# A change to a kernel

A Trainium2 kernel in raw Bass. Each change is traced through the code before it is run; then its result is given, and at the end why.

## The inputs

From the reference program:

~~~python
D_MODEL = 1024
BATCH = 1
SEQ = 512
DEPTH = 2
GRID_W = 64
CTX_LEN = 256
N_MIXERS = 4
MIX_DIFF, MIX_GMLP, MIX_NATTEN, MIX_FOURIER = 0, 1, 2, 3
CTX_READERS = (MIX_DIFF, MIX_NATTEN)
EPS = 1e-6
NEG_INF = -1e30
ROPE_BASE = 10000.0
DA_HEADS = 8
DA_HEAD_DIM = 64
DA_V_DIM = 2 * DA_HEAD_DIM
DA_WIDTH = DA_HEADS * DA_V_DIM
DA_Q_BLOCK = 128
GM_CHUNK = 128
GM_GROUPS = 8
GM_WIDTH = 2 * D_MODEL
GM_GROUP_DIM = GM_WIDTH // GM_GROUPS
NA_HEADS = 16
NA_HEAD_DIM = D_MODEL // NA_HEADS
NA_WIDTH = NA_HEADS * NA_HEAD_DIM
NA_WIN_R = 8
NA_WIN_C = 16
NA_COL_BLOCK = 16
NA_COL_BAND = 2 * NA_COL_BLOCK
FN_GROUPS = 4
N_EXPERTS = 16
EXPERT_DIM = D_MODEL
EC_CAPACITY_FACTOR = 2
kernel_name = 'hybrid_diffusion_trunk'
_drawn_inputs = setup_inputs
def setup_inputs(seed: int = 0) -> dict:
    key = jax.random.key(seed)
    keys = iter(jax.random.split(key, 40))
    def nrm(shape, scale):
        return jax.random.normal(next(keys), shape, jnp.float32) * scale
    def gain(shape):
        return 1.0 + nrm(shape, 0.02)
    n_a, n_b, n_c, n_d = [len(range(kind, DEPTH, N_MIXERS)) for kind in range(N_MIXERS)]
    d = D_MODEL
    return {
        'x': nrm((BATCH, SEQ, d), 1.0),
        'c': nrm((BATCH, d), 1.0),
        'ctx': nrm((BATCH, CTX_LEN, d), 1.0),
        'c_ctx': nrm((d,), 1.0),
        'ada_w': nrm((DEPTH, d, 6 * d), 0.5 * d ** -0.5),
        'ada_b': nrm((DEPTH, 6 * d), 0.01),
        'mixer_norm_g': gain((DEPTH, d)),
        'moe_norm_g': gain((DEPTH, d)),
        'router_w': nrm((DEPTH, d, N_EXPERTS), d ** -0.5),
        'moe_w_gate': nrm((DEPTH, N_EXPERTS, d, EXPERT_DIM), d ** -0.5),
        'moe_w_up': nrm((DEPTH, N_EXPERTS, d, EXPERT_DIM), d ** -0.5),
        'moe_w_down': nrm((DEPTH, N_EXPERTS, EXPERT_DIM, d), EXPERT_DIM ** -0.5),
        'da_w_in': nrm((n_a, d, 3 * DA_WIDTH), d ** -0.5),
        'da_lambda_q1': nrm((n_a, DA_HEAD_DIM), 0.1),
        'da_lambda_k1': nrm((n_a, DA_HEAD_DIM), 0.1),
        'da_lambda_q2': nrm((n_a, DA_HEAD_DIM), 0.1),
        'da_lambda_k2': nrm((n_a, DA_HEAD_DIM), 0.1),
        'da_subln_g': gain((n_a, DA_V_DIM)),
        'da_w_out': nrm((n_a, DA_WIDTH, d), DA_WIDTH ** -0.5),
        'gm_w_in': nrm((n_b, d, 2 * GM_WIDTH), d ** -0.5),
        'gm_v_g': gain((n_b, GM_WIDTH)),
        'gm_w_s': nrm((n_b, GM_GROUPS, GM_CHUNK, GM_CHUNK), GM_CHUNK ** -0.5),
        'gm_b_s': 1.0 + nrm((n_b, GM_GROUPS, GM_CHUNK), 0.02),
        'gm_w_out': nrm((n_b, GM_WIDTH, d), GM_WIDTH ** -0.5),
        'na_w_in': nrm((n_c, d, 3 * NA_WIDTH), d ** -0.5),
        'na_rpb': nrm((n_c, NA_HEADS, 2 * NA_WIN_R - 1, 2 * NA_WIN_C - 1), 0.1),
        'na_w_out': nrm((n_c, NA_WIDTH, d), NA_WIDTH ** -0.5),
        'fn_w_out': nrm((n_d, d, d), d ** -0.5),
        'final_norm_g': gain((d,)),
    }
def setup_inputs(seed=0):
    import zlib
    import numpy as np
    out = dict(_drawn_inputs(seed))
    spreads = {}
    factors = {'ada_b': 3.028,
     'mixer_norm_g': 6.823,
     'moe_norm_g': 6.159,
     'da_lambda_q1': 6.556,
     'da_lambda_k1': 8.0,
     'da_lambda_q2': 6.363,
     'da_lambda_k2': 8.0,
     'da_subln_g': 8.0,
     'gm_v_g': 8.0,
     'gm_b_s': 8.0,
     'final_norm_g': 2.719}
    for name, (base, spread) in spreads.items():
        noise = np.random.default_rng([zlib.crc32(name.encode()), seed]).standard_normal(out[name].shape)
        drawn = base * np.exp(spread * noise) if base else spread * noise
        out[name] = jnp.asarray(drawn.astype(out[name].dtype))
    for name, factor in factors.items():
        out[name] = (out[name] * factor).astype(out[name].dtype)
    return out
~~~

## The kernel

This version passes the check below. Parts that the changes do not touch are left out, as marked.

~~~python
from contextlib import ExitStack
import numpy as np
import concourse.bass as bass
from concourse import mybir
F32 = mybir.dt.float32
F32R = mybir.dt.float32r
BF16 = mybir.dt.bfloat16
I32 = mybir.dt.int32
ALU = mybir.AluOpType
ACT = mybir.ActivationFunctionType
AX = mybir.AxisListType
P = 128
D = 1024
DT = D // P
SEQ = 512
TT = SEQ // P
CTX = 256
CT = CTX // P
KEYS = CTX + SEQ
KT = KEYS // P
GRID_W = 64
EPS = 1e-6
HEADS = 8
HD = 64
# ... lines 25 to 28 left out
NE = 16
CAP = 64
KB = 1024
R_C, R_CC, R_MIX, R_MOE, R_FIN, R_SUB, R_VG, R_N = 0, 8, 16, 32, 48, 56, 57, 73
def rope_tables():
# ... lines 34 to 36 left out
    rows, cols = (t // GRID_W).astype(np.float32), (t % GRID_W).astype(np.float32)
# ... lines 38 to 44 left out
def shape_constants():
    cos, sin = rope_tables()
    ident = np.eye(P, dtype=np.float32)
# ... lines 48 to 51 left out
def build(nc, ctx, t, out):
    base = 16512
# ... lines 54 to 56 left out
    def small(name, shape, dt=F32):
        a = nc.alloc_sbuf_tensor_at(name, shape, dt, offset=base + cursor[0])
        size = int(np.prod(shape[1:])) * (2 if dt == BF16 else 4)
        cursor[0] += (size + 31) // 32 * 32
        assert cursor[0] <= 26 * KB
        return a
    def sem(name):
        return ctx.enter_context(nc.semaphore(name))
    XT = at("XT", 0, [P, DT, SEQ])
    ident = small("ident", [P, P])
# ... lines 67 to 70 left out
    ones_b = small("ones_b", [P, P], BF16)
    CT1 = small("CT1", [P, R_N])
    CT2 = small("CT2", [P, 96])
    silu_c = small("silu_c", [P, DT, 32])
    MOD = small("MOD", [P, 2, 48])
    MODC = small("MODC", [P, 16])
    coef = small("coef", [P, 5, DT])
    rw = small("rw", [P, 2, DT, NE])
    lam4 = at("lam4", 120, [P, 4, HD])
    shift_rw = small("shift_rw", [P, DT, NE])
    const_lg = small("const_lg", [P, NE])
    lam_s = small("lam_s", [P, 4])
    neg_lam = small("neg_lam", [P, 1])
    subg = small("subg", [P, 1])
# ... lines 85 to 90 stand in the diff
    row_ratio = small("row_ratio", [P, 2, 2])
    sum_all = small("sum_all", [P, HEADS * TT])
    AFF = small("AFF", [P, TT, NE])
    PM = small("PM", [P, TT, NE])
    MB = small("MB", [P, TT, NE], BF16)
    LG = small("LG", [P, TT, NE])
    st4 = small("st4", [P, 2, TT])
    aff_c = small("aff_c", [P, 2])
    M8 = small("M8", [NE, 8])
    vsq = small("vsq", [P, TT, 4])
    XR = at("XR", 58, [P, TT, D])
    CR = at("CR", 74, [P, CT, D])
    CXT = at("CXT", 82, [P, DT, CTX])
# ... lines 104 to 121 left out
    QF = at("QF", 58, [P, HEADS, SEQ])
    KF = at("KF", 74, [P, HEADS, KEYS])
    VF = at("VF", 98, [P, KT, D])
    COS = at("COS", 198, [P, SEQ])
    SIN = at("SIN", 200, [P, SEQ])
    QT = at("QT", 202, [P, KEYS])
# ... lines 128 to 133 left out
    AT = [at(f"AT{i}", 150 + 3 * i, [P, KT, P]) for i in range(2)]
    E = [at(f"E{i}", 162 + 6 * i, [P, 2, KEYS]) for i in range(4)]
    OSQ = [at(f"OSQ{i}", 156 + 0.5 * i, [P, P]) for i in range(2)]
    VB = [at(f"VB{i}", (46, 157)[i], [P, KT, P]) for i in range(2)]
    OF = at("OF", 26, [P, HEADS, SEQ])
    DGA = [at("DGA0", 42, [P, TT, P]), at("DGA1", 44, [P, TT, P])]
# ... lines 140 to 155 left out
    OH = at("OH", 178, [P, TT, P])
# ... lines 157 to 160 left out
    YS = at("YS", 188, [P, D])
    YH = at("YH", 192, [P, D], F32R)
    YL = at("YL", 196, [P, D], F32R)
# ... lines 164 to 183 left out
    FG = at("FG", 26, [P, DT, SEQ])
    FO = at("FO", 42, [P, TT, D])
    FSQ = at("FSQ", 58, [P, DT, SEQ])
    ROWF = at("ROWF", 74, [P, SEQ])
    bank = [ctx.enter_context(nc.psum_tensor(f"bank{i}", [P, 512], F32)) for i in range(2)]
    sc_a = ctx.enter_context(nc.psum_tensor("sc_a", [P, 1536], F32))
    sc_b = ctx.enter_context(nc.psum_tensor("sc_b", [P, 1536], F32))
    SCP = [sc_a, sc_b]
    PB = [bank[0][:, :], bank[1][:, :]] + [s[:, 512 * i:512 * i + 512] for s in SCP for i in range(3)]
# ... lines 193 to 209 left out
    s_dve = sem("vector_chain")
# ... lines 211 to 241 left out
        def link(self, ins):
            ins.then_inc(self.s, 1)
            self.n = self.n + 1
            self.eng.wait_ge(self.s, self.n)
    HEAD_PIECES = 16
    STEP = []
    for n, extra in enumerate((3, 3, 3, 3, 4, 0)):
        STEP.append(("w", n // 2, n % 2))
        done = sum(kind == "a" for kind, _, _ in STEP)
# ... lines 251 to 254 left out
        src = t[name] if len(t[name].shape) == 1 else t[name].rearrange("a n -> (a n)")
        rows = src.rearrange("(r p) -> r p", p=P)
# ... lines 257 to 285 left out
    def pe_spread(pe, done, dg, acc, n):
        for i in range(n):
            mm = nc.tensor.matmul(acc[:, i * P:(i + 1) * P], ones[:, :], dg[:, i, :], start=True, stop=True)
        mm.then_inc(done, 1)
    def rsqrt(ch, sums, n, scale):
        v, y, a = nv[:, 0:n], ny[:, 0:n], na[:, 0:n]
        ch.link(nc.vector.tensor_scalar(v, sums, scale, EPS, ALU.mult, ALU.add))
        ch.link(nc.vector.tensor_scalar(y.bitcast(I32), v.bitcast(I32), 1, None, ALU.logical_shift_right))
        ch.link(nc.vector.tensor_scalar(y.bitcast(I32), y.bitcast(I32), -1.0, float(0x5F3759DF), ALU.mult, ALU.add))
        for _ in range(3):
            ch.link(nc.vector.tensor_tensor(a, y, y, ALU.mult))
            ch.link(nc.vector.scalar_tensor_tensor(a, a, -0.5, v, ALU.mult, ALU.mult))
            ch.link(nc.vector.scalar_tensor_tensor(y, a, 1.5, y, ALU.add, ALU.mult))
    def diagonal(dg, n, done, first=0):
# ... lines 300 to 303 left out
    def act_squares(act, N, src, sq, tokens, ready=None):
# ... lines 305 to 334 left out
    def pe_ada(pe, piece, m, landed, bank_=PB[7]):
# ... lines 336 to 341 left out
    def pe_ada_columns(pe, n, bank_=PB[7]):
# ... lines 343 to 423 left out
        for dst, src in SMALL_LOADS:
# ... lines 425 to 467 left out
    def dve_modulation(dst, r, bias, bank_=PB[7]):
        src = bank_.rearrange("p (b g r) -> p g b r", b=4, g=4)[:, :, :, r]
# ... lines 470 to 473 left out
    def dve_head(dve, ch):
# ... lines 475 to 478 left out
        for n in range(12):
            dve.wait_ge(s_xtT, n + 1)
            dst = XT[:, n, :] if n < 8 else CXT[:, 2 * (n - 8):2 * (n - 8) + 2, :].rearrange("p a n -> p (a n)")
# ... lines 482 to 493 left out
        for N, src, u, b in ((nx, XT, U0, 0), (nc_, CXT, UC0, 3)):
# ... lines 495 to 505 left out
        for N, u, n, c0, B in ((nx, U0, 0, CTX, MOD[:, 0, :]), (nc_, UC0, 1, 0, MODC[:, :])):
            for d in range(DT + 1):
# ... lines 508 to 514 left out
                if d > 0:
                    dve.wait_ge(*N("hi", d))
                    nc.vector.tensor_tensor(H0l[:, d - 1, c], u[:, d - 1, :], H0h[:, d - 1, c], ALU.subtract).then_inc(
                        N["lo"], 1)
    def dve_projections(dve):
        with dve.Fori(0, 2) as body:
            for step in range(2):
                for r in range(4):
# ... lines 523 to 528 left out
                    if kind == 0:
                        dst = QF[:, head, :].rearrange("p a n -> p (a n)")
                    else:
                        dst = KF[:, head, CTX:].rearrange("p a n -> p (a n)")
                        nc.vector.tensor_scalar(KF[:, head, 0:CTX].rearrange("p a n -> p (a n)"), QT[:, 0:CTX], 1.0, None,
                                                ALU.mult)
                    nc.vector.tensor_tensor(dst, lat, COS[:, :], ALU.mult).then_inc(s_cos, 1)
# ... lines 536 to 538 left out
                    nc.vector.tensor_tensor(dst, dst, RT[:, :], ALU.add).then_inc(s_rope, 1)
                dve.wait_ge(s_pw, body * 12 + (step * 6 + 8))
                for i, b in enumerate((6, 0, 1)):
                    dst = VF[:, 2 * i:2 * i + 2, bass.ds(body * 512 + step * 256, 256)]
                    nc.vector.tensor_scalar(dst, PB[b].rearrange("p (a n) -> p a n", a=2), 1.0, None, ALU.mult).then_inc(
# ... lines 544 to 546 left out
                dst = MOD[:, bass.ds(body, 1), c:c + 16].rearrange("p a n -> p (a n)")
                dve_modulation(dst, 0, CT2[:, bass.ds(body * 48 + c, 16)]).then_inc(s_mod, 1)
# ... lines 549 to 558 left out
    def pool_projections(pool):
        def lo(body, k):
            pool.wait_ge(s_hi, body * 12 + (k + 1))
            nc.gpsimd.tensor_tensor(st0l[k % 2][:, :, :], raww[k % RW_][:, :, :], st0h[k % 2][:, :, :],
                                    ALU.subtract).then_inc(s_lo, 1)
# ... lines 564 to 588 left out
    s_pv = sem("tile_times_v_ready")
    s_osq = sem("tile_output_copied")
    s_sub = sem("tile_squares_summed")
    PROJ_ADA = HEAD_PIECES + 64
    PROJ_PW = 2 + 24
    PV0 = 256
    SUMS0 = 384
    SLOTS = HEADS * TT
    def over_heads(eng, slot):
# ... lines 598 to 600 left out
        with eng.Fori(1, HEADS // 2 - 1) as body:
# ... lines 602 to 604 left out
        for h in range(2):
            for qt in range(TT):
                slot(HEADS - 2, h, qt)
        for qt in range(TT):
            slot(HEADS, 0, qt)
    def due(base, h, qt, late):
        if not isinstance(base, int):
            return True
        s = (base + h) * TT + qt - late
# ... lines 614 to 619 stand in the diff
        pe.wait_ge(s_mod, 5)
# ... lines 621 to 626 stand in the diff
                    pe.wait_ge(s_qkl, base * 3 + (3 * h + 3))
                if due(base, h, qt, 2):
                    pe.wait_ge(s_exp, s - 1)
                S = SCP[qt % 2]
                q = slice(qt * P, qt * P + P)
# ... lines 632 to 637 left out
            if due(base, h, qt, 3):
                pe.wait_ge(s_at, s * 2 - 4)
            if due(base, h, qt, 4):
                pe.wait_ge(s_osq, s - 3)
            if due(base, h, qt, 2):
# ... lines 643 to 654 stand in the diff
                if qt == 3:
# ... lines 656 to 662 stand in the diff
    def act_attention(act):
        act.wait_ge(s_pw, PROJ_PW)
# ... lines 665 to 670 stand in the diff
                act.wait_ge(s_tra, s - 1)
                src = PB[0].rearrange("p (a n) -> p a n", a=4)
                nc.scalar.activation(AT[qt % 2][:, 0:4, :], src, ACT.Copy).then_inc(s_at, 1)
            if due(base, h, qt, 0):
                if due(base, h, qt, 4):
                    act.wait_ge(s_trb, s - 3)
                act.wait_ge(s_bias, s + 1)
                for j in range(2):
                    ins = nc.scalar.activation(E[qt][:, j, :], SCP[qt % 2][:, j * KEYS:(j + 1) * KEYS], ACT.Exp,
                                               bias=row_bias[:, qt % 2, j:j + 1], scale=HD ** -0.5,
                                               accum_out=row_sum[:, qt % 2, j:j + 1])
                ins.then_inc(s_exp, 1)
            if due(base, h, qt, 3):
                if due(base, h, qt, 5):
                    act.wait_ge(s_sub, s - 4)
# ... lines 686 to 698 stand in the diff
        k = KF[:, head, :].rearrange("p a n -> p (a n)")
        steps = ((Qh[b][0:HD, 0, :], q[0:HD, :]), (Qh[b][HD:P, 1, :], q[HD:P, :]), (Kh[b][:, :], k))
        for n in parts:
            nc.vector.tensor_scalar(*steps[n], 1.0, None, ALU.mult).then_inc(s_qkh, 1)
    def dve_attention(dve):
        dve.wait_ge(s_rope, 1 + 16)
        dve.wait_ge(s_pw, PROJ_PW)
        dve_split_hi(slice(0, 1), 0, range(3))
        for i in range(2):
            for q in (Qh, Ql):
                nc.vector.memset(q[i][HD:P, 0, :].bitcast(F32), 0.0)
                ins = nc.vector.memset(q[i][0:HD, 1, :].bitcast(F32), 0.0)
            ins.then_inc(s_zero, 1)
        def slot(base, h, qt):
# ... lines 713 to 715 left out
            if live:
# ... lines 717 to 720 left out
                dve.wait_ge(s_rat, s * 3 - 1 if begun(base, h, qt, 1) else 1)
                nc.vector.tensor_scalar(row_bias[:, par, :], row_max[:, :], -HD ** -0.5, None, ALU.mult).then_inc(
                    s_bias, 1)
            if due(base, h, qt, 1):
# ... lines 725 to 729 left out
                dst = sum_all[:, bass.ds(s - 1, 1)]
                nc.vector.tensor_scalar(dst, row_sum[:, par, 0:1], 1.0, None, ALU.mult)
                nc.vector.reciprocal(row_ratio[:, par, 0:1], row_sum[:, par, 1:2]).then_inc(s_rat, 1)
# ... lines 733 to 742 left out
    def pool_attention(pool):
# ... lines 744 to 746 left out
        def lo(head, count, b):
            q = QF[:, head, :].rearrange("p a n -> p (a n)")
            k = KF[:, head, :].rearrange("p a n -> p (a n)")
            for n, (dst, src, hi) in enumerate(((Ql[b][0:HD, 0, :], q[0:HD, :], Qh[b][0:HD, 0, :]),
                                                (Ql[b][HD:P, 1, :], q[HD:P, :], Qh[b][HD:P, 1, :]),
                                                (Kl[b][:, :], k, Kh[b][:, :]))):
                pool.wait_ge(s_qkh, count + (n + 1))
                if n > 0:
                    pool.wait_ge(s_qkl, count + n)
                nc.gpsimd.tensor_tensor(dst, src, hi, ALU.subtract).then_inc(s_qkl, 1)
            pool.wait_ge(s_qkl, count + 3)
        def v_of_head(b, columns, count):
            nc.gpsimd.tensor_copy(VB[b][:, :, :], VF[:, :, columns]).then_inc(s_vb, 1)
            pool.wait_ge(s_vb, count)
# ... lines 761 to 776 left out
    s_dga = sem("head_factors_on_diagonal")
    s_osp = sem("head_factors_spread")
    s_on = sem("head_output_normed")
# ... lines 780 to 782 left out
    def split_piece(act, n, src, hi, landed, used, done):
# ... lines 784 to 786 left out
        nc.scalar.activation(hi, src, ACT.Copy).then_inc(done, 1)
    def sp_out_projection(sp, pieces):
        for n in pieces:
            if n == 0:
                sp.wait_ge(s_ada, PROJ_ADA)
                sp.wait_ge(s_lo, RW_ + 24)
                sp.wait_ge(s_rope, 1 + 16)
            if n == 7:
# ... lines 795 to 809 stand in the diff
            if n == 4:
                pe.wait_ge(s_on, HEADS)
            for j in range(2):
                kt = 2 * kp + j
                if chunk == 0:
                    pe.wait_ge(s_ohl, kt + 1)
                for m in range(4):
                    w = slice(m * P, m * P + P)
                    mm = three(PB[4 * (1 - chunk) + m], stoh[n % 2][:, j, w], stol[n % 2][:, j, w], OHh[:, kt, :],
                               OHl[:, kt, :], kt == 0, kt == HEADS - 1)
# ... lines 820 to 826 stand in the diff
        act.wait_ge(s_sub, SLOTS)
        act.wait_ge(s_trb, SLOTS)
        def hi(n):
# ... lines 830 to 832 left out
        for h in range(HEADS):
            act.wait_ge(s_on, h + 1)
            nc.scalar.activation(OHh[:, h, :], OF[:, h, :], ACT.Copy).then_inc(s_ohh, 1)
# ... lines 836 to 839 left out
    def pool_out_projection(pool):
        for n in range(8):
            pool.wait_ge(s_ohi, n + 1)
# ... lines 843 to 869 stand in the diff
            dve.wait_ge(s_ohh, h + 1)
            nc.vector.tensor_tensor(OHl[:, h, :], OF[:, h, :], OHh[:, h, :], ALU.subtract).then_inc(s_ohl, 1)
        dve_router_weights(ch, 0)
        dve_add_to_stream(dve, s_opw, 0, 16, (4, 0), s_xo)
    def dve_add_to_stream(dve, used, layer, gate, banks, done):
        for d in range(DT):
# ... lines 876 to 878 left out
            nc.vector.scalar_tensor_tensor(XT[:, d, :], PB[banks[d // 4] + d % 4], g, XT[:, d, :], ALU.mult,
                                           ALU.add).then_inc(done, 1)
    PAIRS = NE // 2
    PIECES = 12
    class Signals:
        KINDS = dict(
            rwc=("router_weights_ready", 3), fac=("token_factors_ready", 1), soft=("router_softmax_chain", 3), aff=("affinities_ready", 1),
            afft=("affinities_turned", 1), wk=("affinities_by_expert", 1), mask=("chosen_ready", 1),
            maskt=("chosen_turned", 1), mb=("chosen_in_bf16", 1), rank=("ranks_summed", 1),
# ... lines 888 to 898 stand in the diff
        def __init__(self, layer):
            self.layer = layer
        def __getitem__(self, name):
            return self.landed if name == "land" else self.sems[name]
        def __call__(self, name, n, slot=None):
            if name == "land":
                return self.landed[slot], n + self.layer * (PAIRS * PIECES // WR * 16)
# ... lines 906 to 917 left out
    def sp_moe(sp, L, before):
        S = ME[L]
        def load(b, r):
            name = ("moe_w_gate", "moe_w_up", "moe_w_down")[r % 6 // 2]
            src = t[name][L, bass.ds(b * 4 + r // 6, 1), r % 2 * 512:r % 2 * 512 + 512, :]
            sp.dma_start(RING[L][r % WR][:, :, :], src.rearrange("e (a p) n -> p (e a) n", p=P)).then_inc(
# ... lines 924 to 950 left out
    def pe_moe_head(pe, L, N, added):
        S, F = ME[L], FREE[L]
# ... lines 953 to 960 left out
        small = PB[F[5]]
# ... lines 962 to 972 left out
        def tokens(n):
            i, half = n % TT, n // TT
# ... lines 975 to 1011 left out
    def pe_gather(S):
        for d in range(DT):
            for j in range(TT):
# ... lines 1015 to 1024 stand in the diff
                pe.wait_ge(*S("acc", i * DT + (d - DT - 1)))
            w = slice(d * P, d * P + P)
            nc.tensor.matmul(PB[6 + d % 2], YH[:, w], SM[:, :], start=True, stop=False)
            nc.tensor.matmul(PB[6 + d % 2], YL[:, w], SM[:, :], start=False, stop=True).then_inc(S["sc"], 1)
    def pe_moe(pe, L):
        S = ME[L]
        def pair(b, c, first, last):
            i = b * 2 + c
            for a in range(2):
                for m in range(3):
                    if m == 2:
                        if a == 0:
                            if not first:
# ... lines 1038 to 1054 left out
                        elif not last:
                            pe.wait_ge(*S("oh", i + 2))
                            pe.wait_ge(*S("xsa", i + 1))
                            pe.wait_ge(*S("xsb", i + 1))
                            pe_gather(S)
                        pe.wait_ge(*S("hid", i * 2 + (a + 1)))
                        for j in range(4):
                            mm = nc.tensor.transpose(PB[3][:, j * P:j * P + P], HID[:, j * P:j * P + P], ident[:, :])
                        mm.then_inc(S["hidm"], 1)
# ... lines 1064 to 1075 stand in the diff
                            for n in range(2):
                                k = half * 4 + j
                                if m < 2:
                                    x = XS[:, k, a * 64:a * 64 + 64]
                                else:
                                    x = HIDT[:, j, half * 64:half * 64 + 64]
# ... lines 1082 to 1086 left out
        pe_scatter(pe, S, PAIRS)
    def act_moe_head(act, L, N, added):
        S, F = ME[L], FREE[L]
        act_squares(act, N, XT, SQ, SEQ, (added, lambda d: d + 1))
        act.wait_ge(*S("parts", 1))
        nc.scalar.activation(LOGC[:, :], PB[F[1]], ACT.Copy).then_inc(S["pc1"], 1)
        def tokens(n):
            act.wait_ge(*S("hb", n + 1))
            i, half = n % TT, n // TT * 512
            nc.scalar.activation(XTM[:, i, half:half + 512], PB[F[BLOCK[n % 4]]], ACT.Copy,
                                 scale=ny[:, i:i + 1]).then_inc(S["tm"], 1)
# ... lines 1098 to 1102 left out
        nc.scalar.activation(WK[:, :], PB[F[6]][0:NE, :], ACT.Copy).then_inc(S["wk"], 1)
        for n in range(1, 2 * TT):
            tokens(n)
        act_gathered(act, L, 1)
        if L == 0:
            act.wait_ge(s_ada, PROJ_ADA + 16)
# ... lines 1109 to 1115 stand in the diff
        ins.then_inc(S["xsa"], 1)
    def act_moe(act, L):
        S = ME[L]
        def pair(b, c, first, last):
            i = b * 2 + c
            for a in range(2):
                act.wait_ge(*S("used", i * PIECES + (6 * a + 2)))
                if not first or a == 1:
                    act.wait_ge(*S("hid", i * 2 + a))
                nc.scalar.activation(SG[:, :], PB[0], ACT.Silu).then_inc(S["sg"], 1)
                if a == 0:
                    act.wait_ge(*S("smt", i + 1))
                    nc.scalar.activation(SM[:, :], PB[3], ACT.Copy).then_inc(S["sm"], 1)
                    act.wait_ge(*S("afm", i + 1))
                    if not first:
                        act.wait_ge(*S("ys", i * 4))
                    for e in range(2):
                        column = PB[6][:, bass.ds(i * 2 + (e * NE + e), 1)]
                        ins = nc.scalar.activation(aff_c[:, e:e + 1], column, ACT.Copy)
                    ins.then_inc(S["afc"], 1)
                elif not last:
                    act_gathered(act, L, i + 2)
                act.wait_ge(*S("hidm", i * 2 + (a + 1)))
                nc.scalar.activation(HIDT[:, :, :], PB[3].rearrange("p (a n) -> p a n", a=4), ACT.Copy).then_inc(
                    S["hidt"], 1)
                act.wait_ge(*S("used", i * PIECES + (6 * a + 6)))
# ... lines 1142 to 1156 stand in the diff
            for a in range(2):
                ins = nc.vector.tensor_scalar(OH[:, j, a * CAP:a * CAP + CAP], slots[:, :], PM[:, j, e(a)], None,
                                              ALU.is_equal)
        ins.then_inc(S["oh"], 1)
    def dve_router_weights(ch, L):
        S = ME[L]
        n = 2 + 2 * L
        dve_coef(ch, n, MOD[:, L, 32:40], CT1[:, R_MOE + 8 * L:R_MOE + 8 * L + 8])
        for d in range(DT):
            ins = nc.vector.tensor_scalar(shift_rw[:, d, :], rw[:, L, d, :], MOD[:, L, 24 + d:25 + d], None, ALU.mult)
        ins.then_inc(S["rwc"], 1)
        nc.vector.memset(rw_pad[:, :, NE:32], 0.0)
        for d in range(DT):
            ins = nc.vector.tensor_scalar(rw_pad[:, d, 0:NE], rw[:, L, d, :], coef[:, n, d:d + 1], None, ALU.mult)
        ins.then_inc(S["rwc"], 1)
# ... lines 1172 to 1174 left out
    def dve_moe_head(dve, ch, L, N, added):
        S, F = ME[L], FREE[L]
# ... lines 1177 to 1182 left out
        for i in range(TT):
            lg = sums[:, i * NE:i * NE + NE]
            ins = nc.vector.scalar_tensor_tensor(LG[:, i, :], lg, ny[:, i:i + 1], const_lg[:, :], ALU.mult, ALU.add)
# ... lines 1186 to 1188 left out
        for i in range(TT):
            ins = nc.vector.tensor_scalar(LG[:, i, :], LG[:, i, :], st4[:, 0, i:i + 1], None, ALU.subtract)
        ins.then_inc(S["soft"], 1)
        nc.vector.tensor_copy(na[:, 0:TT], ny[:, 0:TT]).then_inc(S["fac"], 1)
# ... lines 1193 to 1195 left out
        for i in range(TT):
            ins = nc.vector.tensor_scalar(AFF[:, i, :], LG[:, i, :], st4[:, 0, i:i + 1], None, ALU.mult)
        ins.then_inc(S["aff"], 1)
        dve.wait_ge(*S("wk", 1))
        for n in range(CAP // 8):
            ch.link(nc.vector.max(M8[:, :], WK[:, :]))
            ch.link(nc.vector.match_replace(WK[:, :], M8[:, :], WK[:, :], -1.0))
# ... lines 1203 to 1208 left out
        ch.link(nc.vector.tensor_tensor(PM[:, :, :], PB[F[5]][:, 0:TT * NE].rearrange("p (a n) -> p a n", a=TT),
                                        MB[:, :, :], ALU.mult))
        dve_one_hots(S, lambda a: slice(a, a + 1))
        dve_gathered(dve, L, 1)
        if L == 0:
            dve.wait_ge(s_adt, 6)
# ... lines 1215 to 1221 stand in the diff
        ins.then_inc(S["xsb"], 1)
    def dve_moe(dve, L):
        S = ME[L]
# ... lines 1225 to 1231 stand in the diff
        def pair(b, c, first, last):
            i = b * 2 + c
            for a in range(2):
                dve.wait_ge(*S("sg", i * 2 + (a + 1)))
                dve.wait_ge(*S("used", i * PIECES + (6 * a + 4)))
                if not first or a == 1:
                    dve.wait_ge(*S("hidm", i * 2 + a))
                nc.vector.tensor_tensor(HID[:, :], PB[1], SG[:, :], ALU.mult).then_inc(S["hid"], 1)
                if a == 0 and not first:
                    add(i)
                if a == 0 and not last:
                    dve.wait_ge(*S("afm", i + 1))
# ... lines 1244 to 1253 stand in the diff
    O_PIECES = D // 512 * (GW // P // 2)
    s_gland = [sem(f"gmlp_w_landed_{i}") for i in range(RAWG)]
    s_ghi = sem("gmlp_w_hi_ready")
# ... lines 1257 to 1270 left out
    def sp_gmlp(sp):
        sp.wait_ge(*ME[0]("used", PAIRS * PIECES))
# ... lines 1273 to 1275 left out
        sp.wait_ge(*ME[0]("sc", PAIRS * DT))
        sp.wait_ge(*ME[0]("yl", PAIRS))
        for n in range(V_PIECES + U_PIECES + O_PIECES):
            if n >= RAWG:
                sp.wait_ge(s_glo, n - RAWG + 1)
            if n < V_PIECES + U_PIECES:
                c = GW + n // 4 * 512 if n < V_PIECES else (n - V_PIECES) // 4 * 512
                src = t["gm_w_in"][0, n % 4 * 256:n % 4 * 256 + 256, c:c + 512]
            else:
                m = n - V_PIECES - U_PIECES
                src = t["gm_w_out"][0, m % 8 * 256:m % 8 * 256 + 256, m // 8 * 512:m // 8 * 512 + 512]
            sp.dma_start(rawg[n % RAWG][:, :, :], src.rearrange("(a p) n -> p a n", p=P)).then_inc(
                s_gland[n % RAWG], 16)
    def pool_gmlp(pool):
        for n in range(V_PIECES + U_PIECES + O_PIECES):
            pool.wait_ge(s_ghi, n + 1)
            nc.gpsimd.tensor_tensor(stgl[n % 2][:, :, :], rawg[n % RAWG][:, :, :], stgh[n % 2][:, :, :],
                                    ALU.subtract).then_inc(s_glo, 1)
    def pe_gmlp(pe):
# ... lines 1295 to 1302 left out
        with pe.Fori(0, 2) as body:
            for c in range(2):
                if c == 1:
                    pe.wait_ge(s_wc, 2)
                for n in range(4):
                    pe.wait_ge(s_glo, body * 8 + (c * 4 + n + 1))
                    for j in range(2):
                        kt = 2 * n + j
                        pe.wait_ge(*ng("lo", kt + 1))
# ... lines 1312 to 1318 left out
        for c in range(4):
            for n in range(4):
                pe.wait_ge(s_glo, V_PIECES + c * 4 + n + 1)
                for j in range(2):
                    kt = 2 * n + j
# ... lines 1324 to 1345 left out
        for n in range(O_PIECES):
            chunk, kp = n // 8, n % 8
            pe.wait_ge(s_glo, V_PIECES + U_PIECES + n + 1)
            for j in range(2):
                kt = 2 * kp + j
                if chunk == 0:
                    pe.wait_ge(s_gl, kt + 1)
# ... lines 1353 to 1362 left out
    def act_gmlp(act):
# ... lines 1364 to 1373 left out
        for i in range(2):
            src = PB[5 + i].rearrange("p (a n) -> p a n", a=4)
            nc.scalar.activation(WST[:, 4 * i:4 * i + 4, :], src, ACT.Copy).then_inc(s_wc, 1)
        def v_tile(c, i):
# ... lines 1378 to 1380 left out
            src = PB[4 * (c % 2) + i].rearrange("p (a n) -> p a n", a=4)
            nc.scalar.activation(v, src, ACT.Gelu_apprx_tanh).then_inc(s_gel, 1)
# ... lines 1383 to 1400 left out
    def dve_gmlp(dve, ch):
# ... lines 1402 to 1406 left out
        dve.wait_ge(*ng("spread", 1))
        dve.wait_ge(*ME[0]("acc", PAIRS * DT))
        for d in range(DT + 1):
# ... lines 1410 to 1412 left out
            if d > 0:
                dve.wait_ge(*ng("hi", d))
                nc.vector.scalar_tensor_tensor(H1l[:, d - 1, :], U1[:, d - 1, :], MOD[:, 1, d - 1:d],
                                               H1h[:, d - 1, :], ALU.add, ALU.subtract).then_inc(ng["lo"], 1)
# ... lines 1417 to 1422 left out
        for f in range(GW // P):
# ... lines 1424 to 1427 left out
            for i in range(TT):
                tok = slice(i * P, i * P + P)
                ins = nc.vector.scalar_tensor_tensor(buf[:, tok], PB[4 + f % 4][:, tok], CT1[:, R_VG + f:R_VG + f + 1],
                                                     BSB[:, f // 2, :], ALU.mult, ALU.add)
            ins.then_inc(s_gt, 1)
# ... lines 1433 to 1438 left out
            nc.vector.tensor_tensor(GL[:, f, :], buf[:, :], GH[:, f, :], ALU.subtract).then_inc(s_gl, 1)
        dve_router_weights(ch, 1)
        for d in range(DT):
            if d % 4 == 0:
# ... lines 1443 to 1449 stand in the diff
    s_fo2 = sem("final_first_halves_ready")
# ... lines 1451 to 1463 stand in the diff
        dve_copy_sums(dve, nf, PB[0], ROWF)
        dve.wait_ge(*nf("sums", 1))
        rsqrt(ch, PB[1][:, 0:TT], TT, 1.0 / D)
# ... lines 1467 to 1484 stand in the diff
            sp.wait_ge(s_fo, i + 1)
            sp.wait_ge(s_fo2, i + 1)
            sp.dma_start(out[0, i * P:i * P + P, :], FO[:, i, :]).then_inc(s_out, 16)
        sp.wait_ge(s_out, TT * 16)
    def before_experts_0(sp):
        def before(r):
            if r == 0:
                sp.wait_ge(s_qkl, 3 * HEADS)
                sp.wait_ge(s_vb, HEADS)
            elif r == 4:
                sp_out_projection(sp, (7,))
                sp.wait_ge(s_ohl, HEADS)
            elif r == 5:
                sp.wait_ge(s_osp, HEADS)
# ... lines 1499 to 1549 left out
        ch = Chain(dve, s_dve)
# ... lines 1551 to 1588 left out
~~~

## The check

Each version is built for the chip and then run in the instruction-level simulator with its race detector on. The run must end, and the outputs must be finite and agree with the reference within bounds. A version can fail by a data race, a semaphore race, a deadlock, NaN or inf, wrong values, a read of memory that it has not written, or a refusal by the build. The simulator fills memory that was never written with NaN and refuses most reads of bytes that still belong to an earlier tile.

## Change 1, to the kernel above

~~~diff
--- before.py
+++ after.py
@@ -85,6 +85,8 @@
     nv = small("nv", [P, HEADS * TT])
     ny = small("ny", [P, HEADS * TT])
     na = small("na", [P, HEADS * TT])
+    fv = small("fv", [P, HEADS * TT])
+    head_f = small("head_f", [P, HEADS * TT])
     row_max = small("row_max", [P, 2])
     row_bias = small("row_bias", [P, 2, 2])
     row_sum = small("row_sum", [P, 2, 2])
@@ -614,6 +616,8 @@
         return 0 <= s < SLOTS
     def begun(base, h, qt, late):
         return not isinstance(base, int) or (base + h) * TT + qt >= late
+    def rest_bank(base):
+        return PB[3] if isinstance(base, int) and base == HEADS else PB[1]
     def pe_attention(pe):
         pe.wait_ge(s_evv, 3 + 12)
         pe.wait_ge(s_evk, 2 + 4 * 2)
@@ -621,6 +625,10 @@
         pe.wait_ge(s_zero, 1)
         def slot(base, h, qt):
             s = base * TT + (TT * h + qt)
+            rest = rest_bank(base)
+            if qt == 2 and isinstance(base, int) and base == HEADS:
+                pe_spread_head(pe, 0)
+                pe_spread_head(pe, 1)
             if due(base, h, qt, 0):
                 if qt == 0:
                     pe.wait_ge(s_qkh, base * 3 + (3 * h + 3))
@@ -643,12 +651,12 @@
                 pe.wait_ge(s_comb, s - 1)
                 src = E[(qt - 2) % 4]
                 for kt in range(KT):
-                    mm = nc.tensor.transpose(PB[kt // 4][:, kt % 4 * P:kt % 4 * P + P], src[:, 0, kt * P:kt * P + P],
+                    mm = nc.tensor.transpose((PB[0], rest)[kt // 4][:, kt % 4 * P:kt % 4 * P + P], src[:, 0, kt * P:kt * P + P],
                                              ident[:, :])
                     if kt in (3, 5):
                         mm.then_inc((s_tra, s_trb)[kt // 4], 1)
             if due(base, h, qt, 4):
-                dst = PB[1][:, bass.ds(s + (SUMS0 - 4), 1)]
+                dst = rest[:, bass.ds(s + (SUMS0 - 4), 1)]
                 nc.tensor.matmul(dst, OSQ[qt % 2][:, :], ones[:, 0:1], start=True, stop=True,
                                  skip_group_check=True).then_inc(s_sub, 1)
             if due(base, h, qt, 3):
@@ -656,7 +664,7 @@
                     pe.wait_ge(s_vb, base + (h + 1))
                 v = VB[h] if qt == 3 else VB[1 - h]
                 for kt in range(KT):
-                    mm = nc.tensor.matmul(PB[1][:, PV0:PV0 + P], v[:, kt, :], AT[(qt - 3) % 2][:, kt, :],
+                    mm = nc.tensor.matmul(rest[:, PV0:PV0 + P], v[:, kt, :], AT[(qt - 3) % 2][:, kt, :],
                                           start=(kt == 0), stop=(kt == KT - 1), skip_group_check=True)
                 mm.then_inc(s_pv, 1)
         over_heads(pe, slot)
@@ -665,6 +673,7 @@
         act.wait_ge(s_ada, PROJ_ADA)
         def slot(base, h, qt):
             s = base * TT + (TT * h + qt)
+            rest = rest_bank(base)
             if due(base, h, qt, 2):
                 if due(base, h, qt, 5):
                     act.wait_ge(s_pv, s - 4)
@@ -686,13 +695,13 @@
                 act.wait_ge(s_pv, s - 2)
             if due(base, h, qt, 2):
                 act.wait_ge(s_trb, s - 1)
-                src = PB[1][:, 0:2 * P].rearrange("p (a n) -> p a n", a=2)
+                src = rest[:, 0:2 * P].rearrange("p (a n) -> p a n", a=2)
                 nc.scalar.activation(AT[qt % 2][:, 4:6, :], src, ACT.Copy).then_inc(s_at, 1)
             if due(base, h, qt, 3):
-                nc.scalar.activation(OSQ[(qt - 3) % 2][:, :], PB[1][:, PV0:PV0 + P], ACT.Square)
+                nc.scalar.activation(OSQ[(qt - 3) % 2][:, :], rest[:, PV0:PV0 + P], ACT.Square)
                 q = (qt - 3) % TT
                 dst = OF[:, bass.ds(base + (h - (qt < 3)), 1), q * P:q * P + P].rearrange("p a n -> p (a n)")
-                nc.scalar.activation(dst, PB[1][:, PV0:PV0 + P], ACT.Copy).then_inc(s_osq, 1)
+                nc.scalar.activation(dst, rest[:, PV0:PV0 + P], ACT.Copy).then_inc(s_osq, 1)
         over_heads(act, slot)
     def dve_split_hi(head, b, parts):
         q = QF[:, head, :].rearrange("p a n -> p (a n)")
@@ -795,15 +804,14 @@
                 sp.wait_ge(s_olo, 3)
             src = t["da_w_out"][0, n % 4 * 256:n % 4 * 256 + 256, n // 4 * 512:n // 4 * 512 + 512]
             sp.dma_start(rawo[n][:, :, :], src.rearrange("(a p) n -> p a n", p=P)).then_inc(s_oland[n], 16)
+    SPREAD = (PB[2], PB[1])
+    def pe_spread_head(pe, h):
+        pe.wait_ge(s_dga, h + 1)
+        if h >= 2:
+            pe.wait_ge(s_on, h - 1)
+        pe_spread(pe, s_osp, DGA[h % 2], SPREAD[h % 2], TT)
     def pe_out_projection(pe):
-        def spread(h):
-            pe.wait_ge(s_dga, h + 1)
-            if h >= 2:
-                pe.wait_ge(s_on, h - 1)
-            pe_spread(pe, s_osp, DGA[h % 2], PB[2 + h % 2], TT)
         pe.wait_ge(s_exp, SLOTS)
-        spread(0)
-        spread(1)
         for n in range(8):
             chunk, kp = n // 4, n % 4
             pe.wait_ge(s_olo, n + 1)
@@ -820,7 +828,7 @@
                 if chunk == 0 and kt + 2 < HEADS:
                     if j == 1:
                         mm.then_inc(s_opw, 1)
-                    spread(kt + 2)
+                    pe_spread_head(pe, kt + 2)
                 elif j == 1:
                     mm.then_inc(s_opw, 1)
     def act_out_projection(act):
@@ -843,27 +851,33 @@
             nc.gpsimd.tensor_tensor(stol[n % 2][:, :, :], rawo[n][:, :, :], stoh[n % 2][:, :, :],
                                     ALU.subtract).then_inc(s_olo, 1)
     def dve_out_projection(dve, ch):
-        n = SLOTS
         dve.wait_ge(s_comb, SLOTS)
-        ch.link(nc.vector.reciprocal(sum_all[:, :], sum_all[:, :]))
-        dve.wait_ge(s_sub, SLOTS)
-        ch.link(nc.vector.tensor_tensor(nv[:, :], PB[1][:, SUMS0:SUMS0 + n], sum_all[:, :], ALU.mult))
-        ch.link(nc.vector.tensor_tensor(nv[:, :], nv[:, :], sum_all[:, :], ALU.mult))
-        rsqrt(ch, nv[:, :], n, 1.0 / P)
-        ch.link(nc.vector.tensor_tensor(ny[:, :], ny[:, :], sum_all[:, :], ALU.mult))
+        def factors(a, b, bank_):
+            c = sum_all[:, a:b]
+            dve.wait_ge(s_sub, b)
+            ch.link(nc.vector.reciprocal(c, c))
+            ch.link(nc.vector.tensor_tensor(fv[:, 0:b - a], bank_[:, SUMS0 + a:SUMS0 + b], c, ALU.mult))
+            ch.link(nc.vector.tensor_tensor(fv[:, 0:b - a], fv[:, 0:b - a], c, ALU.mult))
+            rsqrt(ch, fv[:, 0:b - a], b - a, 1.0 / P)
+            ch.link(nc.vector.tensor_tensor(head_f[:, a:b], ny[:, 0:b - a], c, ALU.mult))
+        done = SLOTS - 4
+        dve.wait_ge(s_osq, done + 1)
+        factors(0, done, PB[1])
         def diag(h):
             if h >= 2:
                 dve.wait_ge(s_osp, h - 1)
             for i in range(TT):
-                ins = nc.vector.tensor_scalar(DGA[h % 2][:, i, :], ident[:, :], ny[:, TT * h + i:TT * h + i + 1], None,
+                ins = nc.vector.tensor_scalar(DGA[h % 2][:, i, :], ident[:, :], head_f[:, TT * h + i:TT * h + i + 1], None,
                                               ALU.mult)
             ins.then_inc(s_dga, 1)
         diag(0)
         diag(1)
-        dve.wait_ge(s_osq, SLOTS)
         for h in range(HEADS):
+            dve.wait_ge(s_osq, TT * (h + 1))
+            if h == 4:
+                factors(done, SLOTS, PB[3])
             dve.wait_ge(s_osp, h + 1)
-            nc.vector.scalar_tensor_tensor(OF[:, h, :], OF[:, h, :], subg[:, :], PB[2 + h % 2], ALU.mult,
+            nc.vector.scalar_tensor_tensor(OF[:, h, :], OF[:, h, :], subg[:, :], SPREAD[h % 2], ALU.mult,
                                            ALU.mult).then_inc(s_on, 1)
             if h + 2 < HEADS:
                 diag(h + 2)
@@ -888,11 +902,11 @@
             hb=("token_blocks_turned", 2 * TT), tm=("token_blocks_ready", 2 * TT), parts=("row_parts_summed", 1),
             pc0=("square_sums_copied", 1), pc1=("logit_parts_copied", 1), oh=("one_hots_ready", PAIRS),
             smt=("one_hots_turned", PAIRS), sm=("one_hots_by_slot_ready", PAIRS), afm=("slot_affinities_summed", PAIRS),
-            afc=("slot_affinities_ready", PAIRS), gath=("tokens_gathered", PAIRS),
+            afc=("slot_affinities_ready", PAIRS), gath=("half_of_tokens_features_gathered", 2 * PAIRS),
             xsa=("gathered_first_half_copied", PAIRS), xsb=("gathered_second_half_copied", PAIRS),
             used=("expert_piece_used", PAIRS * PIECES), sg=("silu_ready", NE), hid=("hidden_ready", NE),
             hidm=("hidden_turned", NE), hidt=("hidden_by_feature_ready", NE), ys=("outputs_scaled", 2 * NE),
-            yh=("outputs_hi_ready", PAIRS), yl=("outputs_lo_ready", PAIRS), sc=("outputs_scattered", PAIRS * DT),
+            yh=("outputs_hi_ready", 2 * PAIRS), yl=("outputs_lo_ready", 2 * PAIRS), sc=("outputs_scattered", PAIRS * DT),
             acc=("outputs_added", PAIRS * DT))
         sems = {k: sem(name) for k, (name, _) in KINDS.items()}
         landed = [sem(f"ring_landed_{i}") for i in range(WR)]
@@ -1015,10 +1029,12 @@
                 mm = nc.tensor.matmul(PB[4 + d // 4][:, d % 4 * P:d % 4 * P + P], XTM[:, j, d * P:d * P + P],
                                       OH[:, j, :], start=(d % 4 == 0 and j == 0), stop=(j == TT - 1),
                                       skip_group_check=True)
-        mm.then_inc(S["gath"], 1)
+            if d % 4 == 3:
+                mm.then_inc(S["gath"], 1)
     def pe_scatter(pe, S, i):
-        pe.wait_ge(*S("yl", i))
         for d in range(DT):
+            if d % 4 == 0:
+                pe.wait_ge(*S("yl", i * 2 - (d == 0)))
             if d == 0:
                 pe.wait_ge(*S("afc", i))
             if d >= 2:
@@ -1064,12 +1080,11 @@
                         pe.wait_ge(*S("hidt", i * 2 + (a + 1)))
                         if a == 1 or not first:
                             pe.wait_ge(*S("ys", i * 4 + (2 * a)))
-                    elif m == 0 and a == 0:
-                        pe.wait_ge(*S("xsa", i + 1))
-                        pe.wait_ge(*S("xsb", i + 1))
-                    elif m == 0:
+                    elif m == 0 and a == 1:
                         pe.wait_ge(*S("hid", i * 2 + 1))
                     for half in range(2):
+                        if m == 0 and a == 0:
+                            pe.wait_ge(*S(("xsa", "xsb")[half], i + 1))
                         r = c * PIECES + a * 6 + m * 2 + half
                         pe.wait_ge(*S("land", b * (TURN // WR * 16) + (r // WR + 1) * 16, r % WR))
                         for j in range(4):
@@ -1109,7 +1124,7 @@
             nc.scalar.activation(ADS[:, :], PB[F[7]], ACT.Copy).then_inc(s_ads, 1)
     def act_gathered(act, L, count):
         S = ME[L]
-        act.wait_ge(*S("gath", count))
+        act.wait_ge(*S("gath", count * 2 - 1))
         for d in range(4):
             ins = nc.scalar.activation(XS[:, d, :], PB[4][:, d * P:d * P + P], ACT.Identity,
                                        bias=MOD[:, L, 24 + d:25 + d], scale=coef[:, 2 + 2 * L, d:d + 1])
@@ -1142,15 +1157,16 @@
                 if a == 0:
                     act.wait_ge(*S("afc", i + 1))
                     if not first:
-                        act.wait_ge(*S("yl", i))
+                        act.wait_ge(*S("yl", i * 2))
                 for half in range(2):
-                    rows = slice(half * 64, half * 64 + 64)
-                    nc.scalar.activation(YS[a * 64:a * 64 + 64, half * 512:half * 512 + 512], PB[2][rows, :], ACT.Copy,
+                    rows, cols = slice(half * 64, half * 64 + 64), slice(half * 512, half * 512 + 512)
+                    nc.scalar.activation(YS[a * 64:a * 64 + 64, cols], PB[2][rows, :], ACT.Copy,
                                          scale=aff_c[rows, a:a + 1]).then_inc(S["ys"], 1)
-            act.wait_ge(*S("ys", i * 4 + 4))
-            if not first:
-                act.wait_ge(*S("sc", i * DT))
-            nc.scalar.activation(YH[:, :], YS[:, :], ACT.Copy).then_inc(S["yh"], 1)
+                    if a == 1:
+                        act.wait_ge(*S("ys", i * 4 + (3 + half)))
+                        if not first:
+                            act.wait_ge(*S("sc", i * DT))
+                        nc.scalar.activation(YH[:, cols], YS[:, cols], ACT.Copy).then_inc(S["yh"], 1)
         over_pairs(act, pair)
     def dve_one_hots(S, e):
         for j in range(TT):
@@ -1215,7 +1231,7 @@
             dve_modulation(MOD[:, 1, 0:16], 0, CT2[:, 48:64], PB[F[7]]).then_inc(s_mod, 1)
     def dve_gathered(dve, L, count):
         S = ME[L]
-        dve.wait_ge(*S("gath", count))
+        dve.wait_ge(*S("gath", count * 2))
         for d in range(4, DT):
             ins = nc.vector.tensor_scalar(XS[:, d, :], PB[5][:, (d - 4) * P:(d - 3) * P], coef[:, 2 + 2 * L, d:d + 1],
                                           MOD[:, L, 24 + d:25 + d], ALU.mult, ALU.add)
@@ -1225,7 +1241,7 @@
         def add(i):
             for d in range(DT):
                 if d == 0 and not (isinstance(i, int) and i == 1):
-                    dve.wait_ge(*S("yl", i))
+                    dve.wait_ge(*S("yl", i * 2))
                 dve.wait_ge(*S("sc", i * DT + (d - DT + 1)))
                 nc.vector.scalar_tensor_tensor(XT[:, d, :], PB[6 + d % 2], MOD[:, L, 40 + d:41 + d], XT[:, d, :],
                                                ALU.mult, ALU.add).then_inc(S["acc"], 1)
@@ -1244,10 +1260,12 @@
                     dve_one_hots(S, lambda a: bass.ds(i * 2 + (2 + a), 1))
             if not last:
                 dve_gathered(dve, L, i + 2)
-            dve.wait_ge(*S("yh", i + 1))
-            if not first:
-                dve.wait_ge(*S("sc", i * DT))
-            nc.vector.tensor_tensor(YL[:, :], YS[:, :], YH[:, :], ALU.subtract).then_inc(S["yl"], 1)
+            for half in range(2):
+                cols = slice(half * 512, half * 512 + 512)
+                dve.wait_ge(*S("yh", i * 2 + (1 + half)))
+                if not first:
+                    dve.wait_ge(*S("sc", i * DT))
+                nc.vector.tensor_tensor(YL[:, cols], YS[:, cols], YH[:, cols], ALU.subtract).then_inc(S["yl"], 1)
         over_pairs(dve, pair)
         add(PAIRS)
     V_PIECES = U_PIECES = GW // 512 * (DT // 2)
@@ -1443,7 +1461,8 @@
                 dve.wait_ge(s_gused, V_PIECES + U_PIECES + 8 * (d // 4 + 1))
             nc.vector.scalar_tensor_tensor(XT[:, d, :], PB[d], MOD[:, 1, 16 + d:17 + d], XT[:, d, :], ALU.mult,
                                            ALU.add).then_inc(s_xg, 1)
-    s_fg = sem("stream_times_gain_ready")
+    s_fg = sem("stream_times_gain_first_half_ready")
+    s_fga = sem("stream_times_gain_second_half_ready")
     s_fny = sem("final_factors_ready")
     s_ft = sem("final_blocks_turned")
     s_fo = sem("final_second_halves_ready")
@@ -1451,13 +1470,16 @@
     s_out = sem("output_written")
     def act_final(act):
         act_squares(act, nf, XT, FSQ, SEQ, (ME[0]["acc"], lambda d: (2 * PAIRS - 1) * DT + d + 1))
+        for d in range(4, DT):
+            nc.scalar.activation(FG[:, d, :], XT[:, d, :], ACT.Copy, scale=CT1[:, R_FIN + d:R_FIN + d + 1]).then_inc(
+                s_fga, 1)
         act.wait_ge(s_fny, 1)
         for n in range(1, 2 * TT, 2):
             act.wait_ge(s_ft, n + 1)
-            nc.scalar.activation(FO[:, n // 2, 512:1024], PB[n], ACT.Copy, scale=ny[:, n // 2:n // 2 + 1]).then_inc(
+            nc.scalar.activation(FO[:, n // 2, 512:1024], PB[(n + 2) % 8], ACT.Copy, scale=ny[:, n // 2:n // 2 + 1]).then_inc(
                 s_fo, 1)
     def dve_final(dve, ch):
-        for d in range(DT):
+        for d in range(4):
             dve.wait_ge(*ME[1]("acc", (PAIRS - 1) * DT + d + 1))
             nc.vector.tensor_scalar(FG[:, d, :], XT[:, d, :], CT1[:, R_FIN + d:R_FIN + d + 1], None, ALU.mult).then_inc(
                 s_fg, 1)
@@ -1467,18 +1489,20 @@
         nc.vector.tensor_copy(st4[:, 0, :], ny[:, 0:TT]).then_inc(s_fny, 1)
         for n in range(0, 2 * TT, 2):
             dve.wait_ge(s_ft, n + 1)
-            nc.vector.tensor_scalar(FO[:, n // 2, 0:512], PB[n], ny[:, n // 2:n // 2 + 1], None, ALU.mult).then_inc(
+            nc.vector.tensor_scalar(FO[:, n // 2, 0:512], PB[(n + 2) % 8], ny[:, n // 2:n // 2 + 1], None, ALU.mult).then_inc(
                 s_fo2, 1)
     def pe_final(pe):
         pe_sums(pe, nf, FSQ, PB[0])
         pe_sums_by_token(pe, nf, ROWF, PB[1])
-        pe.wait_ge(s_fg, DT)
+        pe.wait_ge(s_fg, 4)
         for n in range(2 * TT):
             if n == 1:
+                pe.wait_ge(s_fga, 4)
+            if n == 6:
                 pe.wait_ge(s_fny, 1)
             for j in range(4):
-                mm = nc.tensor.transpose(PB[n][:, j * P:j * P + P], FG[:, n % 2 * 4 + j, n // 2 * P:n // 2 * P + P],
-                                         ident[:, :])
+                mm = nc.tensor.transpose(PB[(n + 2) % 8][:, j * P:j * P + P],
+                                         FG[:, n % 2 * 4 + j, n // 2 * P:n // 2 * P + P], ident[:, :])
             mm.then_inc(s_ft, 1)
     def sp_final(sp):
         for i in range(TT):
~~~

### Trace

1. The hunks in order.
 - `fv` and `head_f`: two new small SBUF tensors, 128 bytes per partition each.
 - `rest_bank`: PB[3] for `base == HEADS`, else PB[1]. PE and ACT use `rest` for late transposes, PV and square sums.
 - PE slot (HEADS, 0, 2) now runs `pe_spread_head` 0 and 1. The spread banks become PB[2] and PB[1].
 - DVE out projection: `factors` in two parts (columns 0..27 from PB[1], 28..31 from PB[3]), with `head_f` and per-head `s_osq` waits.
 - MoE: `gath`, `yh` and `yl` count 16 per layer. Gather, first expert piece, scatter, YH and YL go by halves.
 - Final: FG is split between DVE (`s_fg`) and ACT (`s_fga`). Transposes use PB[(n+2)%8], and `s_fny` is awaited at n=6.

2. Space. `assert cursor[0] <= 26 * KB`, with XT over 0..16 KB and OF at 26, suggests a small area of 10240 bytes starting at 16 KB. The start is not printed. Printed smalls: ident 512, ones_b 256, CT1 320, CT2 384, silu_c 1024, MOD 384, MODC 64, coef 160, rw 1024, shift_rw 512, const_lg 64, three of 32, nv/ny/na 384, fv/head_f 256, four row tensors 128, sum_all 128, AFF 256, PM 256, MB 128, LG 256, st4/aff_c/M8 96, vsq 64. The total is 6752, leaving 3488. The four left-out lines 67 to 70 would need over 872 bytes each to overflow, and a [P,P] F32 is 512. Lines 104 to 121 are not printed, so the total cannot be fully closed.

3. Does PE overwrite scores when it first writes PB[3]? PB[3] is the middle of sc_a, last used by slot 30. At slot 32 PE runs `pe.wait_ge(s_comb, s - 1)`, value 31, so block 30 is combined. That follows its exp, the last reader of sc_a. Slot 31 scores are in sc_b. Closed.

4. Do PE and ACT agree on blocks? At slot 32 PE transposes block 30 (tail to PB[3]), sums block 28 into column 412, and does PV of block 29 in PB[3]. ACT at slot 32 waits `s_pv, s - 2` = 30 before reading the tail and the PV area of the same bank. At slot 33 PE waits `s_osq, s - 3` = 30, so ACT is out of PB[3]. Slot 34 does PV of 31 and sum of 30, and slot 35 the sum of 31 after `s_osq` 32. Sums of blocks 28..31 are thus in PB[3] columns 412..415 and blocks 0..27 in PB[1] 384..411. Later `start=True` matmuls clear bits but not data, as the Trainium skill's PSUM page states, and transposes write columns 0..255, so the sums stay.

5. May DVE read PB[1] early? `factors(0, 28, PB[1])` follows `s_osq >= 29` and `s_sub >= 28`. Count 29 is block 28, done by ACT in slot 31 after its tail copy. That is the last ACT read of PB[1]. PE's slot 31 writes (transposes 29, sum 27, PV 28) precede it through `s_pv`. Later slots use PB[0] and PB[3], apart from the spreads in slot (HEADS, 0, 2), which step 7 takes up. No bank conflict remains.

6. Could PE's new wait at slot 34 deadlock? It needs `s_dga` 1 and 2. DVE needs `s_comb` 32, `s_sub` 28 (PE slot 31) and `s_osq` 29 (ACT slot 31). Block 31's combination needs only its exp. Neither diag(0) nor diag(1) waits for a spread. All come before PE slot 34. The engine main bodies are not printed, so DVE work between the two phases is unseen.

7. Spread banks: head 0 goes to PB[2], whose slot 30 readers are done. Head 1 goes to PB[1] after `s_dga` 2, hence after the linked read in `factors`. Heads 2 and up wait `s_on, h - 1`, so DVE has read that bank. Chunk 0 uses PB[4..7]. Chunk 1 takes PB[0..3] only after `pe.wait_ge(s_on, HEADS)`, which also follows the PB[3] read at h=4.

8. Is `head_f` written in time? diag(6), issued at h=4, reads columns 24..27; diag(7), issued at h=5, reads 28..31, written at h=4. There `s_sub` 32 implies `s_osq` 32, so ACT and PE have left PB[3]. At h=0 DVE needs `s_ohh` 1 before h=1; ACT reaches it after `s_sub` 32, which needs no further DVE step. OF head h is covered by `s_osq >= 4(h+1)`. `rsqrt` copies from `fv` to `nv`, and every step is linked. DGA covers 42..46 KB, beside OF (26..42) and VB0 (46..49). Score operands are dead after `s_comb` 32; lines 128 to 133 are left out.

9. Gather: `gath` rises at d=3 and d=7. ACT waits 2·count-1 and reads PB[4]; DVE waits 2·count and reads PB[5]. For pair 0 these are 1 and 2; for the last, 15 and 16. PE is writing PB[5] while ACT reads PB[4]: different banks. Old XS reads are before the gather on PE, and the Trainium skill's TensorE page states matmuls complete in program order. Closed.

10. First piece: half 0 waits `xsa` and reads XS[0..3]; half 1 waits `xsb` and reads XS[4..7]. Is PB[0] free with `xsa` alone? Its reader, ACT's Silu of the previous a=1, is before `act_gathered`. PB[1], read by DVE for HID, is written at m=1, after `xsb`. Closed.

11. YH and YL: in pair i, `ys` 4i+3 releases YH[:, 0:512], and 4i+4 the other half; `sc` i·8 frees the previous pair's tiles. ACT's later YS write is in columns 512..1023 while DVE subtracts columns 0..511. Scatter d=0..3 needs `yl` 2i-1, d=4..7 needs 2i; i=1 gives 1 and 2, i=8 gives 15 and 16. YS is rewritten only after `yl` 2i. Could ACT's `sc` wait before the last `ys` block PE? The previous pair's scatter belongs to a=0, m=2, before that point. `i * 2 - (d == 0)` subtracts a bool, numerically 1 or 0.

12. A stale count: `sp.wait_ge(*ME[0]("yl", PAIRS))` still asks 8 of 16. Is YL or YS then overwritten early? The line before waits `sc` PAIRS·DT = 64, reached only when PE has passed `yl` 16. The weak wait is harmless. Left-out waits on these names cannot be judged.

13. Final. ACT writes FG[4..7] after `act_squares` has waited every last `acc`, so XT is final and the scatters are done. PE waits `s_fg` 4 for n=0 and `s_fga` 4 at n=1, the first use of d=4..7. Banks run 2,3,4,5,6,7,0,1. DVE's last adds from PB[6] and PB[7] precede its FG writes, so `s_fg` 4 covers n=4 and 5. n=6 and 7 reuse PB[0] and PB[1] after `s_fny`, which follows the sum copy and rsqrt. DVE reads 2,4,6,0 and ACT 3,5,7,1, matching n. `ny` is complete before `s_fny`.

14. Weighing. No printed line gives a fault. The riskiest new access is the PE spread of head 1 into PB[1] during attention, closed by `pe.wait_ge(s_dga, h + 1)` behind `dve.wait_ge(s_osq, done + 1)`. Remaining risk lies in left-out waits on the renumbered semaphores and in DGA's earlier writes. The forecast is a pass.

Verdict before the run: it passes the check (chance of passing: 85 in 100).

### Result

The version passed the check.

## Why change 1 passed

A near version failed with a data race:

~~~text
PsumBankConflict: PSUM bank conflict (core 0): DVE READ(bank1) and the earlier PE WRITE(bank1) both use PSUM bank 1, partitions 0-31, and nothing orders them: the earlier instruction is PE instruction #2176 and engine DVE is only synchronized with PE instructions through #2170.
Prior Instruction I-2927 :  PE Matmult out=[dt.float32@bank1_set+256:[[512, 128], [1, 128]]] in=[dt.float32@AT0_134_set+640:[[768, 128], [1, 128]], dt.float32@VB1_143_set+640:[[768, 128], [1, 128]]] start_tensor_calc=False stop_tensor_calc=True tile_size=(128, 128) tile_position=(0, 0)  update:S[tile_times_v_ready]++1
[cut]
~~~

From that version to this one:

~~~diff
--- before.py
+++ after.py
@@ -862,4 +862,5 @@
             ch.link(nc.vector.tensor_tensor(head_f[:, a:b], ny[:, 0:b - a], c, ALU.mult))
         done = SLOTS - 4
+        dve.wait_ge(s_osq, done + 1)
         factors(0, done, PB[1])
         def diag(h):
~~~

The easiest place to break it is the early read of PB[1] in `factors(0, done, PB[1])`, issued while PE can still be in its attention slots.

In slot 31 (base 6, h 1, qt 3) PE first sums block 27, which raises `s_sub` to 28. It then writes block 28's six PV matmuls into the same bank at `PV0`. `dve.wait_ge(s_sub, b)` with b = 28 is therefore met before those writes.

The added `dve.wait_ge(s_osq, done + 1)` asks for 29. ACT reaches that only after reading block 28's PV result behind `s_pv`, so it orders both PE's last attention write and ACT's last read of PB[1]. From slot 32 `rest` is PB[3].

The near version lacks only that line. Its message names the PE matmul at bank1+256 with AT0 and VB1 at +640, which is `kt` = 5, updating `tile_times_v_ready`. DVE was synchronised through #2170, and #2176 is six later. That fits the sum followed by six PV matmuls.

The rule is that two engines may not touch one bank and quadrant unordered. It comes from the message and from the Trainium skill's PSUM page.

The trace in hindsight. The forecast was right. Step 5 decided it: it counts `s_osq` 29 as block 28 and places the slot 31 writes (transposes of 29, sum of 27, PV of 28) before it. It does not say that `s_sub` 28 alone would be too early, which the near run shows. Step 14 ranks the PE spread into PB[1] as riskiest, yet credits the same `s_osq` wait. Step 2 (lines 67 to 70 and 104 to 121), step 6 (unprinted engine bodies), step 8 (lines 128 to 133) and step 12 (unseen waits on renumbered semaphores) rested on left-out lines; the pass settles these doubts for this build, though those about order not for a chip.

To carry over. When a reader of a shared PSUM bank is moved earlier, check that its semaphore follows the other engines' earlier writes and reads in the whole bank, and not only the write of the columns it reads.
